# A change to a kernel

A Trainium2 kernel in raw Bass. Each change is traced through the code before it is run; then its result is given, and at the end why.

## The inputs

From the reference program:

~~~python
D_MODEL = 1024
BATCH = 1
SEQ = 512
DEPTH = 2
GRID_W = 64
CTX_LEN = 256
EPS = 1e-6
ROPE_BASE = 10000.0
Q_BLOCK = 128
NEG_INF = -1e30
A_HEADS = 4
A_NOPE = 128
A_ROPE = 64
A_V = 128
A_Q_RANK = 256
A_KV_RANK = 128
B_HEADS = 8
B_KV_HEADS = 2
B_HD = 64
WINDOW = 128
C_HEADS = 4
C_DK = 64
C_DV = 128
C_DECAY_RANK = 16
C_DECAY_TEMP = 16.0
C_CHUNK = 64
D_HEADS = 4
D_KV_HEADS = 2
D_HD = 128
N_BRANCH = 4
BRANCH_W = 512
D_FF = 4 * D_MODEL
A_COLS = A_Q_RANK + A_KV_RANK + A_ROPE
B_COLS = (B_HEADS + 2 * B_KV_HEADS) * B_HD
C_COLS = 2 * C_HEADS * C_DK + 2 * C_HEADS * C_DV + 2 * C_DECAY_RANK
D_COLS = (D_HEADS + 2 * D_KV_HEADS) * D_HD
GATE_COLS = N_BRANCH * D_MODEL
IN_SPLITS = (A_COLS, B_COLS, C_COLS, D_COLS, GATE_COLS)
IN_COLS = A_COLS + B_COLS + C_COLS + D_COLS + GATE_COLS
kernel_name = 'hybrid_parallel_mixer_flow_block'
_drawn_inputs = setup_inputs
def setup_inputs(seed: int = 0) -> dict:
    key = jax.random.key(seed)
    ks = jax.random.split(key, 24)
    f32 = jnp.float32
    L, D = DEPTH, D_MODEL
    def nrm(k, shape, scale):
        return jax.random.normal(k, shape, f32) * scale
    def gain(k, shape):
        return 1.0 + 0.05 * jax.random.normal(k, shape, f32)
    return {
        'x': nrm(ks[0], (BATCH, SEQ, D), 1.0),
        'c': nrm(ks[1], (BATCH, D), 1.0),
        'ctx': nrm(ks[2], (BATCH, CTX_LEN, D), 1.0),
        'c_ctx': nrm(ks[3], (D,), 1.0),
        'ada_w': nrm(ks[4], (L, D, 6 * D), 0.5 * D ** -0.5),
        'ada_b': nrm(ks[5], (L, 6 * D), 0.01),
        'norm1_w': gain(ks[6], (L, D)),
        'norm2_w': gain(ks[7], (L, D)),
        'w_in': nrm(ks[8], (L, D, IN_COLS), D ** -0.5),
        'mla_q_norm_w': gain(ks[9], (L, A_Q_RANK)),
        'mla_w_uq': nrm(ks[10], (L, A_Q_RANK, A_HEADS * (A_NOPE + A_ROPE)), A_Q_RANK ** -0.5),
        'mla_kv_norm_w': gain(ks[11], (L, A_KV_RANK)),
        'mla_w_ukv': nrm(ks[12], (L, A_KV_RANK, A_HEADS * (A_NOPE + A_V)), A_KV_RANK ** -0.5),
        'swa_sink': nrm(ks[13], (L, B_HEADS), 1.0),
        'gla_w_decay': nrm(ks[14], (L, 2, C_DECAY_RANK, C_HEADS * C_DK), C_DECAY_RANK ** -0.5),
        'gla_b_decay': nrm(ks[15], (L, 2, C_HEADS * C_DK), 0.01),
        'gla_norm_w': gain(ks[16], (L, C_DV)),
        'gqa_q_norm_w': gain(ks[17], (L, D_HD)),
        'gqa_k_norm_w': gain(ks[18], (L, D_HD)),
        'w_branch': nrm(ks[19], (L, N_BRANCH, BRANCH_W, D), BRANCH_W ** -0.5),
        'w_o': nrm(ks[20], (L, D, D), D ** -0.5),
        'mlp_w1': nrm(ks[21], (L, D, D_FF), D ** -0.5),
        'mlp_w2': nrm(ks[22], (L, D_FF, D), D_FF ** -0.5),
        'final_norm_w': gain(ks[23], (D,)),
    }
def setup_inputs(seed=0):
    import zlib
    import numpy as np
    out = dict(_drawn_inputs(seed))
    spreads = {}
    factors = {'norm1_w': 3.5,
     'mla_q_norm_w': 8.0,
     'mla_kv_norm_w': 8.0,
     'swa_sink': 64.0,
     'gla_b_decay': 8.0,
     'gla_norm_w': 7.152,
     'gqa_q_norm_w': 8.0,
     'gqa_k_norm_w': 8.0}
    for name, (base, spread) in spreads.items():
        noise = np.random.default_rng([zlib.crc32(name.encode()), seed]).standard_normal(out[name].shape)
        drawn = base * np.exp(spread * noise) if base else spread * noise
        out[name] = __import__('jax').numpy.asarray(drawn.astype(out[name].dtype))
    for name, factor in factors.items():
        out[name] = (out[name] * factor).astype(out[name].dtype)
    return out
~~~

## The kernel

This version passes the check below. Parts that the changes do not touch are left out, as marked.

~~~python
import numpy as np
import concourse.bass as bass
from concourse import mybir
from contextlib import ExitStack, contextmanager
P = 128
D_MODEL, SEQ, CTX, DEPTH, GRID_W = 1024, 512, 256, 2, 64
T = SEQ + CTX
KT = D_MODEL // P
NB, LB = T // P, SEQ // P
EPS, ROPE_BASE, NEG_INF = 1e-6, 10000.0, -1e30
A_HEADS, A_NOPE, A_ROPE, A_V, A_Q_RANK, A_KV_RANK = 4, 128, 64, 128, 256, 128
B_HEADS, B_KV, B_HD, WINDOW = 8, 2, 64, 128
B_GROUP = B_HEADS // B_KV
C_HEADS, C_DK, C_DV, C_RANK, C_TEMP = 4, 64, 128, 16, 16.0
D_HEADS, D_KV, D_HD = 4, 2, 128
N_BRANCH, BRANCH_W, D_FF = 4, 512, 4096
BK = BRANCH_W // P
# ... lines 18 to 22 left out
C_K = C_Q + C_HEADS * C_DK
C_V = C_K + C_HEADS * C_DK
C_R = C_V + C_HEADS * C_DV
C_LR = C_R + C_HEADS * C_DV
# ... lines 27 to 29 left out
BRANCH_INDEX = {"A": 0, "B": 1, "C": 2, "D": 3}
# ... lines 31 to 34 left out
N_GATE = N_BRANCH * KT
MOD_SHIFT1, MOD_SCALE1, MOD_GATE1, MOD_SHIFT2, MOD_SCALE2, MOD_GATE2 = (KT * n for n in range(6))
PROJ = {
    "C": [("r", h) for h in range(4)] + [("misc", 0), ("q", 0), ("q", 1), ("k", 0), ("k", 1)] + [("v", h) for h in range(4)],
    "A": [("ckv", 0), ("cq", 0), ("cq", 1)],
    "B": [("k", 0)] + [("q", j) for j in range(4)] + [("v", 0)],
    "D": [("q", j) for j in range(4)] + [("k", 0), ("k", 1), ("v", 0), ("v", 1)],
# ... lines 42 to 47 stand in the diff
               {"C": LEVEL_GATES + 5 * WHOLE_GATES[1], "A": 2, "B": 5, "D": 3})
FIRST_GATE = [{b: sum(n_gates[a] for a in BRANCHES[:n]) for n, b in enumerate(BRANCHES)} for n_gates in LATER_GATES]
COL, N_COLS = {}, 0
for _name, _n in (("ada_b", ADA_TILES), ("norm1", KT), ("norm2", KT), ("final", KT), ("a_q", 2), ("a_kv", 1),
                  ("c_norm", 1), ("d_q", 1), ("d_k", 1), ("c_bias", C_HEADS), ("sink", B_HEADS)):
# ... lines 53 to 55 left out
    def __init__(self, sem, unit=1, half=False, credit=0):
        self.sem, self.unit, self.half, self.credit = sem, unit, half, credit
# ... lines 58 to 62 left out
    def next(self, sig, n=1):
        if self.turn is None:
            self.taken[sig] = self.taken.get(sig, 0) + n
            return self.taken[sig] * sig.unit + sig.credit
        self.body[sig] = self.body.get(sig, 0) + n
        first = (self.taken.get(sig, 0) + self.body[sig]) * sig.unit + sig.credit
        return self.turn * (self.per_turn(sig) * sig.unit) + first
# ... lines 70 to 92 left out
    def next(self, slot, sig):
        free = self.last(slot)
        self.declared[sig] = self.declared.get(sig, 0) + 1
        self.held[slot] = (sig.sem, self.declared[sig] + sig.credit)
        return free
    def job_before_last(self, counts, x, sig):
        before = self.declared.get(sig, 0) + sig.credit - 1 + x
# ... lines 100 to 102 left out
        for k, slot in enumerate(last_two):
            self.held[slot] = (sig.sem, self.declared[sig] + sig.credit - 1 + k)
def build(nc, w_ada, w8, w_gate, w_merge, xT, cvec, cols_d, small_d, wdec_d, tabs_d, const_d, glamask_d, winmask_d, out):
# ... lines 106 to 108 left out
    with ctx:
# ... lines 110 to 118 left out
        R_X, R_H, R_M, R_Y, R_S = 0, KT, 3 * KT, 4 * KT, 5 * KT
# ... lines 120 to 127 left out
        SS = rows("SS", R_S, N_ROWS - R_S)
        QY = rows("QY", R_Y + BK, BK)
        qq, kk = rows("qq", R_M, C_HEADS), rows("kk", R_M + C_HEADS, C_HEADS)
# ... lines 131 to 188 left out
        slot = [ctx.enter_context(nc.psum_tensor(f"slot{k}", [P, 1024], f32)) for k in range(4)]
# ... lines 190 to 195 left out
        g_kept = nc.dram_tensor("g_kept", [N_GATE, P, T], f32, kind="Internal").ap()
# ... lines 197 to 215 left out
        gate_ready, z_read = sig("gate_ready"), sig("z_read")
# ... lines 217 to 226 left out
        squared, sum_done, ln_read, rstd_ready = sig("squared"), sig("sum_done"), sig("ln_read"), sig("rstd_ready")
# ... lines 228 to 239 left out
        oc_done, oc_read, y_full, sil_ready = sig("oc_done"), sig("oc_read"), sig("y_full"), sig("sil_ready")
# ... lines 241 to 250 left out
        def col(layer, name, k=0):
            return cols[:, layer, COL[name] + k:COL[name] + k + 1]
# ... lines 253 to 258 stand in the diff
            nq = queries(layer) // P
            if branch == "B":
                for g in range(B_KV):
                    for n in range(nq):
                        keys = [m for m in (n - 1, n, n + 1) if 0 <= m < LB] if n < LB else []
                        for j in range(B_GROUP):
                            tiles.append(dict(last=j == B_GROUP - 1, first=j == 0, g=g, j=j, n=n, keys=keys + list(range(LB, NB)),
                                              lat=len(keys), col=j * P, width=B_GROUP * P))
            else:
                for h in range(4):
                    for blocks, keys in ((range(LB), range(NB)), (range(LB, NB), range(LB, NB))):
                        if blocks[0] >= nq:
                            continue
                        for n in blocks:
                            tiles.append(dict(last=n == blocks[-1], first=n == blocks[0], h=h, n=n, keys=list(keys),
                                              col=(n - blocks[0]) * P, width=len(blocks) * P, q0=blocks[0] * P))
            return tiles
        def outputs(branch, layer):
            return C_HEADS if branch == "C" else sum(t["last"] for t in attention_tiles(branch, layer))
# ... lines 278 to 286 left out
        def later_steps(branch, layer, hooks):
            n = LEVEL_GATES if branch == "C" else LATER_GATES[layer][branch]
            steps = [[] for _ in range(hooks)]
# ... lines 290 to 296 left out
        def later_ends(branch, layer, hooks):
            return [[(j, part) for j, part, _, end in step if end == KT] for step in later_steps(branch, layer, hooks)]
# ... lines 299 to 302 left out
        EARLY = next(n for n, (kind, j) in enumerate(PROJ["C"]) if kind == "v")
        EARLY_COPIES = sum(kind != "r" for kind, _ in PROJ["C"][:EARLY])
# ... lines 305 to 308 left out
        SCALE = {"A": (A_NOPE + A_ROPE) ** -0.5, "B": B_HD ** -0.5, "D": D_HD ** -0.5}
        PB = {"A": [XS[:, k, :] for k in range(3)] + [SS[:, 9, :]], "B": [SS[:, 3 + k, :] for k in range(4)], "D": [SS[:, 3 + k, :] for k in range(4)]}
        PT = {"A": at("PT_A", [NB, SEQ], f32, (R_S + 4) * ROW), "B": at("PT_B", [NB, SEQ], f32, (R_S + 7) * ROW)}
        PT["D"] = PT["B"]
# ... lines 313 to 317 left out
        VT = {"C": [XS[:, 4, :], XS[:, 5, :]], "B": [SS[:, 6, :], SS[:, 6, :]], "D": [XS[:, 6, :], XS[:, 7, :]]}
# ... lines 319 to 322 left out
        acc, qi, ki, kit = SS[:, 7, :], SS[:, 8, :], SS[:, 9, :], SS[:, 10, :]
# ... lines 324 to 330 left out
        SQ = {"A": [SS[:, 9, :], SS[:, 10, :]], "D": [SS[:, 0, :], SS[:, 1, :]]}
        RSTD = {"A": [XS[:, 3, :], XS[:, 4, :]], "D": [SS[:, 2, :], SS[:, 3, :]]}
        ROT = {"A": SS[:, 10, :], "B": SS[:, 7, :], "D": SS[:, 11, :]}
        def rotated(branch, kind, j):
            if branch == "B":
                return QT[(1 + j if kind == "q" else 0) % 3]
            return QY[:, j, :] if kind == "q" else KD[:, j, :]
# ... lines 338 to 345 left out
        for sizes, n_gates in zip(SIZES, LATER_GATES):
            for b in BRANCHES:
                sizes += [KT] * (N_PROJ[b] + n_gates[b]) + [BK] * KT
# ... lines 349 to 361 left out
        ADA_STEPS = {"first": [x for x in range(2, 2 * KT) for _ in range(2 if x in (9, 12) else 1)],
# ... lines 363 to 390 left out
        def _(sp):
# ... lines 392 to 410 left out
            def keep_logits(layer, end):
                nonlocal kept
                nq = queries(layer)
                while kept < end:
                    sp.wait_ge(logits_copied.sem, 2 * N_GATE + kept + 1 if layer else 2 * kept + 2)
                    sp.dma_start(g_kept[kept][:, 0:nq], logits_out[:, 0:nq]).then_inc(logits_saved.sem, 16)
                    kept += 1
            def bring_logits(layer, g, x):
# ... lines 419 to 421 left out
                sp.wait_ge(logits_saved.sem, 16 * (layer * N_GATE + g + x + 1))
                if x >= 2:
                    sp.wait_ge(gate_ready.sem, merges - 1)
# ... lines 425 to 432 left out
            for layer in range(DEPTH):
                gate_jobs, kept = [], 0
                for b in BRANCHES:
                    outs += outputs(b, layer)
                    for k in range(N_PROJ[b]):
                        keep_logits(layer, sum(j <= jobs - 4 for j in gate_jobs))
# ... lines 439 to 441 left out
                    for j in range(LATER_GATES[layer][b]):
                        keep_logits(layer, sum(j <= jobs - 4 for j in gate_jobs))
                        gate_jobs.append(jobs)
                        weights(w_gate[layer * N_GATE + len(gate_jobs) - 1], KT)
                        if j > 0:
                            ada_tile(layer, len(gate_jobs) - 2)
                    first = BRANCHES.index(b) * KT
                    for x in range(KT + 1):
                        keep_logits(layer, sum(j <= jobs - 4 for j in gate_jobs))
                        if x < KT:
# ... lines 452 to 461 stand in the diff
            for k in range(KT):
                sp.wait_ge(out_ready.sem, k + 1)
# ... lines 464 to 466 left out
        def _(pool):
# ... lines 468 to 473 left out
            def tables(b, layer):
                if b == "C":
                    pool.dma_start(tab[64:64 + 2 * C_RANK, 0:C_HEADS * P], wdec_d[layer]).then_inc(tab_in.sem, 16)
                else:
                    pool.dma_start(tab[:, :], tabs_d[1 if b == "D" else 0]).then_inc(tab_in.sem, 16)
                if b == "A":
                    pool.dma_start(w_small[:, :], small_d[layer]).then_inc(small_in.sem, 16)
            for layer in range(DEPTH):
# ... lines 482 to 489 left out
                tables("C", layer)
                for b, after in zip(BRANCHES, BRANCHES[1:] + "M"):
                    if b == "C":
                        pool.wait_ge(copied.sem, w.next(copied, COPIES["C"] + (OTHER_COPIES if layer else 0)))
                        for h in range(C_HEADS):
                            for n, m in enumerate(LEVELS):
# ... lines 496 to 501 left out
                                pool.wait_ge(e_ready.sem, w.next(e_ready))
                                pool.tensor_tensor(ks[level_buffer(n)][:, 0:nq], kk[:, h, 0:nq], ee[level_buffer(n)][:, 0:nq], ALU.mult).then_inc(k_ready.sem, 1)
# ... lines 504 to 509 stand in the diff
                            for side in range(2):
                                pool.dma_start(cs_kept[side], cs[:, side * KT:(side + 1) * KT]).then_inc(cs_saved.sem, 16)
                    else:
                        if layer == 0:
                            pool.wait_ge(cs_saved.sem, w.next(cs_saved, 2))
                            rows_in = cs_kept.rearrange("s p k -> s (p k)").unsqueeze(0).to_broadcast([P, 2, D_MODEL])
# ... lines 516 to 522 stand in the diff
                if layer < DEPTH - 1:
                    modulation_tiles((layer + 1) * ADA_TILES)
        @block.tensor
        def _(pe):
# ... lines 527 to 554 left out
            def last_job(x_high, x_low, n, release, hold_last=False):
                p = jobs[0] % 2
                w_high, w_low = weights()
                (lo, mid, _), (_, hi, _) = halves(n)
# ... lines 559 to 579 left out
            def last_sum(n):
                _, (mid, hi, _) = halves(n)
# ... lines 582 to 598 left out
            def two_jobs(x_high, x_low, n, release, per_k, between={}, pieces=None):
# ... lines 600 to 608 left out
                elif n == pieces[-1][2]:
                    steps = [(k, [(bank, *part) for bank, part in enumerate((a, b) for a, b, _ in halves(n)) if lo <= part[0] and part[1] <= hi])
                             for k, lo, hi, _ in pieces]
                else:
                    steps = [(k, ((0, lo, hi),)) for k, lo, hi, _ in pieces if hi <= n]
# ... lines 614 to 707 left out
            def last_column():
                mm(later_cols, mod_g_t[(N_GATE - 1) % 2][:, :], sel).then_inc(column_ready.sem, 1)
# ... lines 710 to 725 left out
            def rotate_within(n):
                def within():
                    pe.wait_ge(copied.sem, slots.declared[copied] - 1)
                    rotate(1 + 2 * ((n - 1) % 2), rotated("B", *PROJ["B"][n - 1]))
# ... lines 730 to 735 left out
            def project(branch, nq):
                plan = PROJ[branch]
                for n in range(len(plan) + 1):
# ... lines 739 to 767 left out
                    elif branch == "D":
                        pe.wait_ge(squared.sem, w.next(squared))
                        ones_sum(beside, SQ["D"][(n - 1) % 2], nq if kind == "q" else T, ln_read).then_inc(sum_done.sem, 1)
                    elif branch == "A":
                        pe.wait_ge(squared.sem, w.next(squared))
                        if kind == "cq":
                            ones_sum(1, SQ["A"][1 - j], nq, ln_read, j == 0, j == 1).then_inc(sum_done.sem, 1)
                        else:
                            ones_sum(3, SQ["A"][0], T, ln_read).then_inc(sum_done.sem, 1)
# ... lines 777 to 779 left out
            def branch_c(layer, nq):
                nc_q = nq // P
                pe.wait_ge(copied.sem, w.next(copied, COPIES["C"] - EARLY_COPIES))
                chain_begins()
                steps = later_steps("C", layer, C_HEADS * (len(LEVELS) + 1))
                def output(h):
                    pe.wait_ge(state_ready.sem, w.next(state_ready))
                    pe.wait_ge(lvl_read.sem, w.next(lvl_read, len(LEVELS)))
                    pe.wait_ge(*slots.next("c1", oc_read))
# ... lines 789 to 793 left out
                    pe.wait_ge(squared.sem, w.next(squared))
# ... lines 795 to 847 left out
            def branch_a(nq):
# ... lines 849 to 867 left out
                for n, (kind, h) in enumerate(order):
# ... lines 869 to 876 left out
                    if n in (2, 3):
                        pe.wait_ge(copied.sem, w.next(copied, N_PROJ["A"] + A_HEADS + NB + 1 if n == 2 else 1))
# ... lines 879 to 1008 left out
            for layer in range(DEPTH):
# ... lines 1010 to 1017 left out
                for b in BRANCHES:
# ... lines 1019 to 1028 left out
                    if b in "BD":
                        pe.wait_ge(copied.sem, w.next(copied, COPIES[b] - (b == "B")))
                        pe.wait_ge(roped.sem, w.next(roped, sum(kind != "v" for kind, _ in PROJ[b])))
# ... lines 1032 to 1039 left out
        def _(act):
# ... lines 1041 to 1067 left out
            def rsqrt(src, n, dim, rstd, sums_to_take=1):
                act.wait_ge(sum_done.sem, w.next(sum_done, sums_to_take))
                act.activation(rstd[:, 0:n], src[:, 0:n], ACT.Ln, scale=1.0 / dim, bias=epsc[:, 0:1]).then_inc(ln_read.sem, 1)
                act.wait_ge(ln_read.sem, w.next(ln_read))
                act.activation(rstd[:, 0:n], rstd[:, 0:n], ACT.Exp, scale=-0.5).then_inc(rstd_ready.sem, 1)
# ... lines 1073 to 1109 left out
            def first_norm(n, gain, shift_at):
                act.wait_ge(part_summed.sem, w.next(part_summed))
                rsqrt(slot[1], n, D_MODEL, tmp[:, 2, :])
# ... lines 1113 to 1123 left out
            def norm(n, shift_at, updated, wave=False):
                _, (mid, end, _) = halves(n)
                def rstd_of(half):
                    lo, hi, _ = halves(n)[half]
# ... lines 1128 to 1166 left out
            def decays(layer, h):
                act.wait_ge(z_done.sem, w.next(z_done))
                done(act.activation(diff[0][:, 0:T], decay_slot(h)[:, 0:T], ACT.Abs, bias=col(layer, "c_bias", h)))
                done(act.activation(diff[0][:, 0:T], diff[0][:, 0:T], ACT.Exp, scale=-1.0))
                act.activation(diff[0][:, 0:T], diff[0][:, 0:T], ACT.Ln, bias=1.0).then_inc(abs_ready.sem, 1)
            def project(branch, layer, nq, context_parts=None):
                plan = PROJ[branch]
                def copy_out(n, kind, j, s):
                    nn = nq if kind in ("r", "q", "cq") else T
                    if kind == "r":
                        act.activation(QY[:, j, 0:nn], s[:, 0:nn], ACT.Sigmoid).then_inc(sil_ready.sem, 1)
                    elif kind == "misc":
                        act.activation(misc, s[:, 0:T], ACT.Copy).then_inc(copied.sem, 1)
                    elif branch == "C" and kind in "qk":
# ... lines 1181 to 1188 left out
                    elif branch == "A":
                        act.activation(SQ["A"][n % 2][:, 0:nn], s[:, 0:nn], ACT.Square).then_inc(squared.sem, 1)
# ... lines 1191 to 1195 left out
                    else:
                        act.activation(SQ["D"][n % 2][:, 0:nn], s[:, 0:nn], ACT.Square).then_inc(squared.sem, 1)
                        act.activation(QY[:, j, 0:nn] if kind == "q" else KD[:, j, 0:nn], s[:, 0:nn], ACT.Copy).then_inc(copied.sem, 1)
                def split_into_high(kind, j):
# ... lines 1200 to 1209 left out
                    if (kind, j) == PROJ["B"][-2]:
# ... lines 1211 to 1214 left out
                if branch == "C":
                    act.preload_act_table(ACT.Sigmoid)
                for n in range(len(plan) + 1):
                    if n < len(plan):
# ... lines 1219 to 1223 left out
                        if branch == "C" and n == 1 and context_parts is not None:
                            context_parts()
                    if branch == "C" and n == EARLY:
# ... lines 1227 to 1236 left out
                    elif branch == "A" and kind == "ckv":
                        rsqrt(slot[3], T, A_KV_RANK, RSTD["A"][1], 1)
                    elif branch == "D":
                        if n > 2:
                            act.wait_ge(normed.sem, w.next(normed))
                        rsqrt(slot[beside], nq if kind == "q" else T, D_HD, RSTD["D"][(n - 1) % 2])
                if branch == "B":
                    act.wait_ge(split_low.sem, w.next(split_low, B_SPLITS - 2))
                if branch == "A":
                    rsqrt(slot[1], nq, A_Q_RANK, RSTD["A"][0], 2)
                if branch == "D":
                    act.wait_ge(normed.sem, w.next(normed, 2))
            def branch_c(layer, nq):
                f, b = slice(0, C_DK), slice(C_DK, P)
                hooks = len(LEVELS) + 1
                ends = later_ends("C", layer, C_HEADS * hooks)
                def gates_out(h, n):
                    for j, part in ends[h * hooks + n]:
# ... lines 1255 to 1264 stand in the diff
                def levels_over():
                    act.wait_ge(q_ready.sem, w.next(q_ready, 2))
                    act.wait_ge(k_ready.sem, w.next(k_ready, 2))
                for h in range(C_HEADS):
# ... lines 1269 to 1272 left out
                    act.activation(ee[0][b, 0:T], diff[0][b, 0:T], ACT.Exp, scale=1.0 / C_TEMP)
                    act.activation(ee[1][f, 0:T], diff[0][f, 0:T], ACT.Exp, scale=1.0 / C_TEMP)
# ... lines 1275 to 1281 stand in the diff
                            act.wait_ge(inter_qk.sem, w.next(inter_qk))
                        if n >= 2:
                            act.wait_ge(q_ready.sem, w.next(q_ready))
# ... lines 1285 to 1287 left out
                        d = diff[level_buffer(n)][:, 0:nq].rearrange("p (b s) -> p b s", s=2 * m)
                        e = ee[level_buffer(n)][:, 0:nq].rearrange("p (b s) -> p b s", s=2 * m)
                        act.activation(e[:, :, 0:m], d[:, :, 0:m], ACT.Exp, scale=-1.0 / C_TEMP)
# ... lines 1291 to 1296 stand in the diff
                            act.activation(kit, slot[0][:, 0:T], ACT.Copy).then_inc(kt_copied.sem, 1)
                            for i in range(1, WHOLE_GATES[layer]):
                                whole_out(layer, i, True)
# ... lines 1300 to 1304 left out
                            ins.then_inc(acc_first.sem, 1)
                    gates_out(h, hooks - 3)
                    gates_out(h, hooks - 2)
# ... lines 1308 to 1314 stand in the diff
                for i in range(WHOLE_GATES[layer]):
                    whole_out(layer, i, i + 1 < WHOLE_GATES[layer])
            def branch_a(layer, nq):
# ... lines 1318 to 1328 left out
                for h in range(A_HEADS):
                    act.wait_ge(proj_done.sem, w.next(proj_done))
                    act.activation(QY[:, h, 0:nq], slot[2 * (h % 2)][:, 0:nq], ACT.Copy).then_inc(copied.sem, 1)
# ... lines 1332 to 1341 left out
            def attention(branch, layer):
# ... lines 1343 to 1346 left out
                for i in range(len(tiles) + LAG + 2):
# ... lines 1348 to 1352 left out
                    if LAG < i <= len(tiles) + LAG:
                        tile = tiles[i - LAG - 1]
                        for lo, hi in key_units(tile):
                            act.wait_ge(prob_t.sem, w.next(prob_t))
                            act.activation(PT[branch][:, lo:hi, tile["col"]:tile["col"] + P],
# ... lines 1358 to 1362 left out
                    if i < len(tiles):
# ... lines 1364 to 1367 left out
                        if branch == "B":
                            head = tile["g"] * B_GROUP + tile["j"]
                            act.activation(sink_e[:, s:s + 1], col(layer, "sink", head), ACT.Exp, bias=negmax[:, s:s + 1])
# ... lines 1371 to 1377 left out
            def merge(branch, nq):
                act.preload_act_table(ACT.Sigmoid)
                for x in range(KT):
# ... lines 1381 to 1386 left out
                    act.activation(tmp[:, p, 0:nq], logits_in[x % 2][:, 0:nq], ACT.Sigmoid).then_inc(gate_ready.sem, 1)
# ... lines 1388 to 1448 left out
            for layer in range(DEPTH):
# ... lines 1450 to 1461 left out
                for b in BRANCHES:
                    project(b, layer, nq, context_parts)
                    if b == "C":
                        branch_c(layer, nq)
                    if b == "A":
                        branch_a(layer, nq)
                    if b != "C":
# ... lines 1469 to 1482 left out
        def _(dve):
# ... lines 1484 to 1505 left out
            def last_column():
                dve.wait_ge(column_ready.sem, w.next(column_ready))
                dve.tensor_copy(mod[:, ADA_FIRST + N_GATE - 1, :], later_cols).then_inc(column_read.sem, 1)
                dve.wait_ge(column_read.sem, w.next(column_read, N_GATE))
# ... lines 1510 to 1530 left out
            def norm(n, gain, shift_at, second_half, wave=False):
# ... lines 1532 to 1539 left out
                def scale(i):
# ... lines 1541 to 1545 left out
                    dve.scalar_tensor_tensor(out=norm_row(k)[:, lo:hi], in0=X[:, k, lo:hi], scalar=gain[:, k, side:side + 1],
                                             in1=tmp[:, 2, lo:hi], op0=ALU.mult, op1=ALU.mult).then_inc(scaled.sem, 1)
# ... lines 1548 to 1579 left out
            def last_norm(n, layer, second_half):
                for i, (lo, hi, _) in enumerate(halves(n)):
# ... lines 1582 to 1584 left out
                    dve.scalar_tensor_tensor(out=M[:, 0, lo:hi], in0=X[:, 0, lo:hi], scalar=col(layer, "final", 0), in1=tmp[:, 2, lo:hi],
                                             op0=ALU.mult, op1=ALU.mult).then_inc(half_own.sem if i == 0 else out_ready.sem, 1)
                for k in range(1, KT):
                    dve.scalar_tensor_tensor(out=M[:, k, 0:n], in0=X[:, k, 0:n], scalar=col(layer, "final", k), in1=tmp[:, 2, 0:n],
                                             op0=ALU.mult, op1=ALU.mult).then_inc(out_ready.sem, 1)
            def last_half(k, where, gate_at, n, half):
                lo, hi, side = halves(n)[half]
                return dve.scalar_tensor_tensor(out=X[:, k, lo:hi], in0=slot[where][:, half * SEQ:half * SEQ + hi - lo],
                                                scalar=mod[:, gate_at + k, side:side + 1], in1=X[:, k, lo:hi], op0=ALU.mult, op1=ALU.add)
# ... lines 1594 to 1602 left out
            def first_norm(layer):
# ... lines 1604 to 1607 left out
                def piece_columns(c):
# ... lines 1609 to 1618 left out
                    dve.tensor_tensor(gain1[:, two, :], gain1[:, two, :], nw, ALU.mult).then_inc(gain_ready.sem, 1)
                def scale(k):
                    if k >= 2:
                        low_part(k - 2, T)
                    dve.tensor_tensor(tmp[:, k % 2, 0:T], X[:, k, 0:T], tmp[:, 2, 0:T], ALU.mult).then_inc(scaled.sem, 1)
# ... lines 1624 to 1641 left out
            def rope(row, rotated_at, t, parts=P, src=None):
# ... lines 1643 to 1645 left out
                dve.tensor_tensor(t[r, 0:SEQ], rotated_at[r, 0:SEQ], sin_t[r, :], ALU.mult).then_inc(rot_read.sem, 1)
                done(dve.tensor_tensor(row[r, 0:SEQ], src[r, 0:SEQ], cos_t[r, :], ALU.mult))
                dve.wait_ge(rot_read.sem, w.next(rot_read))
                dve.tensor_tensor(row[r, 0:SEQ], row[r, 0:SEQ], t[r, 0:SEQ], ALU.add).then_inc(roped.sem, 1)
            def decay_sums(layer, h):
                f, b = slice(0, C_DK), slice(C_DK, P)
                dve.wait_ge(abs_ready.sem, w.next(abs_ready))
                dve.tensor_scalar(la, decay_slot(h)[:, 0:T], col(layer, "c_bias", h), 0.0, ALU.add, ALU.min).then_inc(la_read.sem, 1)
# ... lines 1654 to 1658 left out
                for c in range(NB):
                    ins = dve.tensor_tensor_scan(cx[:, c, 1:P], ones[:, 0:P - 1], lc[:, c, 0:P - 1], 0.0, ALU.mult, ALU.add)
# ... lines 1661 to 1667 left out
            def project(branch, layer, nq, context_parts=None):
                plan = PROJ[branch]
                for n in range(len(plan) + 1):
                    if n < len(plan):
# ... lines 1672 to 1674 left out
                        if kind == "r":
                            dve.wait_ge(sil_ready.sem, w.next(sil_ready))
                            dve.tensor_tensor(QY[:, j, 0:nq], slot[2 * p][:, 0:nq], QY[:, j, 0:nq], ALU.mult).then_inc(r_read.sem, 1)
                        if branch == "C" and n == 1 and context_parts is not None:
                            context_parts()
                    if branch == "C" and n == EARLY:
                        decay_sums(layer, 0)
                    if n > 0 and branch == "D" and plan[n - 1][0] in "qk":
                        kind, j = plan[n - 1]
                        nn = nq if kind == "q" else T
                        row = QY[:, j, 0:nn] if kind == "q" else KD[:, j, 0:nn]
                        dve.wait_ge(rstd_ready.sem, w.next(rstd_ready))
                        dve.scalar_tensor_tensor(out=row, in0=row, scalar=col(layer, "d_" + kind), in1=RSTD["D"][(n - 1) % 2][:, 0:nn],
                                                 op0=ALU.mult, op1=ALU.mult).then_inc(normed.sem, 1)
                    if branch == "D" and n >= 2 and plan[n - 2][0] in "qk":
                        rope(rotated(branch, *plan[n - 2]), slot[1 + 2 * (n % 2)], ROT[branch])
                        dve.wait_ge(roped.sem, w.next(roped))
            def rope_and_split(nq, n):
                rope(rotated("B", *PROJ["B"][n]), slot[1 + 2 * (n % 2)], ROT["B"])
                dve.wait_ge(roped.sem, w.next(roped))
                split_into_low(nq, *PROJ["B"][n])
# ... lines 1696 to 1708 left out
            def branch_c(layer, nq):
                f, b = slice(0, C_DK), slice(C_DK, P)
                dve.wait_ge(copied.sem, w.next(copied, COPIES["C"] + (OTHER_COPIES if layer else 0)))
                dve.wait_ge(r_read.sem, w.next(r_read, 4))
                hooks = len(LEVELS) + 1
                ends = later_ends("C", layer, C_HEADS * hooks)
# ... lines 1715 to 1722 left out
                        for j, part in ends[h * hooks + n]:
                            later_low(part == last_part(layer))
# ... lines 1725 to 1736 stand in the diff
                    dve.tensor_tensor(Yl[:, h, 0:nq], QY[:, h, 0:nq], Yh[:, h, 0:nq].bitcast(f32), ALU.subtract).then_inc(y_low.sem, 1)
                for h in range(C_HEADS):
# ... lines 1739 to 1760 left out
                    dve.wait_ge(inter_e.sem, w.next(inter_e))
                    dve.tensor_tensor(ki, kk[:, h, :], ee[1], ALU.mult)
# ... lines 1763 to 1770 stand in the diff
                    def state_step(step):
                        for part, order in orders:
# ... lines 1773 to 1775 left out
                            else:
                                ins = dve.scalar_tensor_tensor(out=state[part, dst, :], in0=state[part, src, :], scalar=dec[part, src:src + 1],
                                                               in1=ds[part, src, :], op0=ALU.mult, op1=ALU.add)
                        return ins
                    for n, m in enumerate(LEVELS):
# ... lines 1781 to 1792 left out
                        q3 = qs[level_buffer(n)][:, 0:nq].rearrange("p (b s) -> p b s", s=2 * m)
                        e3 = ee[level_buffer(n)][:, 0:nq].rearrange("p (b s) -> p b s", s=2 * m)
                        s3 = qq[:, h, 0:nq].rearrange("p (b s) -> p b s", s=2 * m)
# ... lines 1796 to 1801 stand in the diff
                            gates_out(h, 0)
                        if n == 2:
                            dve.wait_ge(ds_done.sem, w.next(ds_done))
# ... lines 1805 to 1814 left out
                    if h + 1 < C_HEADS:
                        decay_sums(layer, h + 1)
                    gates_out(h, hooks - 1)
                    overlay(len(LEVELS))
                    gates_low(h, hooks - 2)
# ... lines 1820 to 1826 stand in the diff
            def branch_a(layer, nq):
                dve.wait_ge(rstd_ready.sem, w.next(rstd_ready))
                dve.scalar_tensor_tensor(out=XS[:, 2, :], in0=XS[:, 2, :], scalar=col(layer, "a_kv"), in1=RSTD["A"][1],
                                         op0=ALU.mult, op1=ALU.mult).then_inc(normed.sem, 1)
                dve.wait_ge(rstd_ready.sem, w.next(rstd_ready))
                for k in range(2):
                    dve.scalar_tensor_tensor(out=XS[:, k, 0:nq], in0=XS[:, k, 0:nq], scalar=col(layer, "a_q", k), in1=RSTD["A"][0][:, 0:nq],
                                             op0=ALU.mult, op1=ALU.mult).then_inc(normed.sem, 1)
                rope(KR, ROTATED_A[0], ROT["A"], A_ROPE, src=misc)
# ... lines 1836 to 1839 left out
                for j in range(2):
                    rope(QR[:, j, :], ROTATED_A[1 - j], ROT["A"])
# ... lines 1842 to 1852 left out
            def attention(branch, layer):
# ... lines 1854 to 1856 left out
                for i in range(len(tiles) + LAG + 2):
# ... lines 1858 to 1860 left out
                    if i < len(tiles):
# ... lines 1862 to 1866 left out
                        if branch == "B":
                            head = tile["g"] * B_GROUP + tile["j"]
                            ins = dve.tensor_scalar(negmax[:, s:s + 1], rowmax[:, s:s + 1], -SCALE[branch], nsink[:, head:head + 1], ALU.mult, ALU.min)
                        else:
                            ins = dve.tensor_scalar(negmax[:, s:s + 1], rowmax[:, s:s + 1], -SCALE[branch], None, ALU.mult)
                        ins.then_inc(max_ready.sem, 1)
                    if 1 <= i <= len(tiles):
# ... lines 1874 to 1881 left out
                        dve.tensor_scalar(pb, pb, recip[:, s:s + 1], None, ALU.mult).then_inc(prob_ready.sem, 1)
                    for j, part in over:
                        later_low(part == last_part(layer) and j + 1 < LATER_GATES[layer][branch])
                    if i - 1 > LAG and tiles[i - LAG - 2]["last"]:
                        dve.wait_ge(y_high.sem, w.next(y_high))
                        for (lo_, ps), (hi_, _) in zip(output_parts(branch, tiles[i - LAG - 2], Yl), output_parts(branch, tiles[i - LAG - 2], Yh)):
                            ins = dve.tensor_tensor(lo_, ps, hi_.bitcast(f32), ALU.subtract)
                        ins.then_inc(y_low.sem, 1)
            def ada_product(t, loop):
# ... lines 1891 to 1896 left out
                dve.tensor_tensor(ada_prod[t % 2][:, 0:n, :], cs_rows[:, 0:n, :], tile, ALU.mult).then_inc(ada_read.sem, 1)
            def modulation_ready(layer, first, end, gain, name, scale_at):
# ... lines 1899 to 1902 left out
                dve.tensor_tensor(gain[:, :, :], gain[:, :, :], nw, ALU.mult).then_inc(gain_ready.sem, 1)
            def merge(branch, layer, nq):
                for x in range(KT):
# ... lines 1906 to 1912 left out
                    dve.wait_ge(gate_ready.sem, w.next(gate_ready))
                    dve.wait_ge(job_done.sem, w.next(job_done))
                    g, z, m = tmp[:, p, 0:nq], slot[2 * p][:, 0:nq], M[:, x, 0:nq]
                    if branch == BRANCHES[0]:
                        dve.tensor_tensor(m, g, z, ALU.mult).then_inc(z_read.sem, 1)
                    else:
                        t = tmp[:, 2 + p, 0:nq]
                        dve.tensor_tensor(t, g, z, ALU.mult).then_inc(z_read.sem, 1)
# ... lines 1921 to 1932 left out
            def mlp(nq, layer):
                n = jobs[0] % N_JOBS
                ada = layer < DEPTH - 1
                def group(first_tile, loop):
# ... lines 1937 to 1942 left out
                    for x in range(2 * KT):
# ... lines 1944 to 1963 left out
                        if x < KT:
                            dve.wait_ge(relu_ready.sem, w.next(relu_ready))
                            dve.tensor_tensor(in_banks(tmp[:, 2 + p, 0:nq], first, x, nq), hidden_out(p, first, x, nq),
                                              in_banks(tmp[:, p, 0:nq], first, x, nq), ALU.mult).then_inc(ff_read.sem, 1)
# ... lines 1968 to 1989 left out
            def add_to_x(k, where, gate_at, n):
                for lo, hi, side in sides(n):
                    ins = dve.scalar_tensor_tensor(out=X[:, k, lo:hi], in0=slot[where][:, lo:hi], scalar=mod[:, gate_at + k, side:side + 1],
                                                   in1=X[:, k, lo:hi], op0=ALU.mult, op1=ALU.add)
# ... lines 1994 to 2003 left out
            dve.tensor_tensor(cs_wide[:, :, 0:2], cs[:, :].rearrange("p (k s) -> p k s", s=2), cv[:, :].rearrange("p (k s) -> p k s", s=2),
                              ALU.mult).then_inc(cs_ready.sem, 1)
            for layer in range(DEPTH):
                nq = queries(layer)
                sinks = cols[:, layer, COL["sink"]:COL["sink"] + B_HEADS]
                dve.tensor_scalar(nsink[:, :], sinks, -1.0, None, ALU.mult).then_inc(nsink_ready.sem, 1)
# ... lines 2010 to 2021 left out
                for b in BRANCHES:
# ... lines 2023 to 2025 left out
                    if b == "C":
# ... lines 2027 to 2029 left out
                    if b == "A":
                        branch_a(layer, nq)
                    if b != "C":
# ... lines 2033 to 2071 left out
def kernel(x, c, ctx, c_ctx, ada_w, ada_b, norm1_w, norm2_w, w_in, mla_q_norm_w, mla_w_uq, mla_kv_norm_w, mla_w_ukv,
# ... lines 2073 to 2084 left out
    for l in range(DEPTH):
# ... lines 2086 to 2108 left out
        per = lambda a: a.reshape(-1, P).T
# ... lines 2110 to 2142 left out
~~~

## The check

Each version is built for the chip and then run in the instruction-level simulator with its race detector on. The run must end, and the outputs must be finite and agree with the reference within bounds. A version can fail by a data race, a semaphore race, a deadlock, NaN or inf, wrong values, a read of memory that it has not written, or a refusal by the build. The simulator fills memory that was never written with NaN and refuses most reads of bytes that still belong to an earlier tile. The race detector takes semaphore waits and drains, with what follows from them, as order. Queue order serves between TensorE's matmuls and transposes, except in the row-tile case below; on another engine it does not order a compute instruction's write after an earlier compute instruction's read, whatever the distance. It also counts as data races, when nothing orders them, two engines on one PSUM bank and 32-partition quadrant, reads included; two matmuls from different row tiles of one tiling mode into one bank and quadrant; and two Pool instructions in which different Q7 cores both read or both write the same 16 partitions, the cores being counted from each operand's start partition. A wait on an engine's compute instruction covers its earlier compute instructions. Most reads of SBUF or PSUM bytes last written under another tensor's name are refused, padding included.

## Change 1, to the kernel above

~~~diff
--- before.py
+++ after.py
@@ -42,6 +42,7 @@
 }
 FIRST_PIECES = KT // 2
 X_PIECES = 4
+GATES_FIRST = 3
 N_PROJ = {b: len(PROJ[b]) for b in BRANCHES}
 LEVEL_GATES, WHOLE_GATES = 12, (1, 2)
 LATER_GATES = ({"C": LEVEL_GATES + 5 * WHOLE_GATES[0], "A": 3, "B": 8, "D": 4},
@@ -253,6 +254,7 @@
         COPIES = {b: sum({"r": 0, "v": 2}.get(kind, 1) for kind, _ in PROJ[b]) for b in BRANCHES}
         B_SPLITS = sum(kind != "v" for kind, _ in PROJ["B"])
         COPIES["A"] += A_HEADS + A_HEADS // 2 + A_HEADS + NB
+        OTHER_SQUARES = N_PROJ["A"] + sum(kind != "v" for kind, _ in PROJ["D"])
         OTHER_COPIES = sum(COPIES[b] for b in BRANCHES[1:])
         def attention_tiles(branch, layer):
             tiles = []
@@ -452,10 +454,13 @@
                             weights(w_merge[layer * N_GATE + first + x], BK)
                         if x == 0:
                             ada_tile(layer, len(gate_jobs) - 1)
+                        if x == 1:
+                            keep_logits(layer, len(gate_jobs) - 1)
                         if x >= 1:
-                            keep_logits(layer, len(gate_jobs))
                             bring_logits(layer, first, x - 1)
                             merges += 1
+                        if x == 1:
+                            keep_logits(layer, len(gate_jobs))
                 for k in range(KT + 2 * FF_GROUPS * KT):
                     weights(w8[at8], KT)
                     at8 += 1
@@ -504,6 +509,7 @@
                         pool.wait_ge(lvl_done.sem, w.next(lvl_done, 2))
                     pool.wait_ge(y_low.sem, w.next(y_low, outputs(b, layer)))
                     if after != "M":
+                        pool.wait_ge(gate_ready.sem, w.next(gate_ready, GATES_FIRST if b == "C" else KT))
                         tables(after, layer)
                         if layer == 0 and b == "C":
                             pool.wait_ge(cs_packed.sem, w.next(cs_packed))
@@ -516,7 +522,7 @@
                             pool.dma_start(cs_rows[:, :, :], rows_in).then_inc(cs_back.sem, 16)
                         per = KT // X_PIECES
                         for c in range(X_PIECES):
-                            pool.wait_ge(gate_ready.sem, w.next(gate_ready, N_GATE - KT + per if c == 0 else per))
+                            pool.wait_ge(gate_ready.sem, w.next(gate_ready, KT - GATES_FIRST + per if c == 0 else per))
                             piece = slice(c * per, (c + 1) * per)
                             src = xT if layer == 0 else x_kept
                             pool.dma_start(X[:, piece, 0:nq], src[:, piece, 0:nq]).then_inc(x_in[c].sem, 16)
@@ -1255,10 +1261,9 @@
                         later_out(layer, part)
                         later_high(part == last_part(layer))
                 later_begins()
-                def norm_factors():
+                def output_squares():
                     act.wait_ge(oc_done.sem, w.next(oc_done))
                     act.activation(kit[:, 0:nq], slot[1][:, 0:nq], ACT.Square).then_inc(squared.sem, 1)
-                    rsqrt(slot[0], nq, C_DV, kit)
                 def output_high(h):
                     act.wait_ge(y_full.sem, w.next(y_full))
                     act.activation(Yh[:, h, 0:nq], QY[:, h, 0:nq], ACT.Copy).then_inc(y_high.sem, 1)
@@ -1275,7 +1280,7 @@
                     act.activation(ee[1][b, 0:T], cumy[b, 0:T], ACT.Exp, scale=1.0 / C_TEMP)
                     act.activation(dec[:, :], tot[:, :], ACT.Exp, scale=1.0 / C_TEMP).then_inc(inter_e.sem, 1)
                     if h > 0:
-                        norm_factors()
+                        output_squares()
                         act.wait_ge(lvl_done.sem, w.next(lvl_done, len(LEVELS)))
                     for n, m in enumerate(LEVELS):
                         if n == 0:
@@ -1291,6 +1296,7 @@
                         act.activation(e[:, :, m:2 * m], d[:, :, m:2 * m], ACT.Exp, scale=1.0 / C_TEMP).then_inc(e_ready.sem, 1)
                         if n == 0:
                             if h > 0:
+                                rsqrt(slot[0], nq, C_DV, kit)
                                 output_high(h - 1)
                             whole_out(layer, 0, True)
                             act.wait_ge(kt_done.sem, w.next(kt_done))
@@ -1308,7 +1314,8 @@
                     if h + 1 < C_HEADS:
                         decays(layer, h + 1)
                     gates_out(h, hooks - 1)
-                norm_factors()
+                output_squares()
+                rsqrt(slot[0], nq, C_DV, kit)
                 act.wait_ge(lvl_done.sem, w.next(lvl_done, len(LEVELS)))
                 levels_over()
                 output_high(C_HEADS - 1)
@@ -1725,12 +1732,14 @@
                 def whole_out(more=True):
                     later_out(layer, last_part(layer))
                     later_low(more)
-                def readout(h):
+                def gated_output(h):
+                    dve.wait_ge(squared.sem, w.next(squared, 1 + (OTHER_SQUARES if layer and h == 0 else 0)))
+                    dve.scalar_tensor_tensor(out=QY[:, h, 0:nq], in0=slot[1][:, 0:nq], scalar=col(layer, "c_norm"), in1=QY[:, h, 0:nq],
+                                             op0=ALU.mult, op1=ALU.mult).then_inc(oc_read.sem, 1)
+                def normed_output(h):
+                    dve.wait_ge(oc_read.sem, w.next(oc_read))
                     dve.wait_ge(rstd_ready.sem, w.next(rstd_ready))
-                    dve.tensor_tensor(kit[:, 0:nq], slot[1][:, 0:nq], kit[:, 0:nq], ALU.mult).then_inc(oc_read.sem, 1)
-                    dve.wait_ge(oc_read.sem, w.next(oc_read))
-                    dve.scalar_tensor_tensor(out=QY[:, h, 0:nq], in0=kit[:, 0:nq], scalar=col(layer, "c_norm"), in1=QY[:, h, 0:nq],
-                                             op0=ALU.mult, op1=ALU.mult).then_inc(y_full.sem, 1)
+                    dve.tensor_tensor(QY[:, h, 0:nq], QY[:, h, 0:nq], kit[:, 0:nq], ALU.mult).then_inc(y_full.sem, 1)
                 def output_low(h):
                     dve.wait_ge(y_full.sem, w.next(y_full))
                     dve.wait_ge(y_high.sem, w.next(y_high))
@@ -1763,8 +1772,6 @@
                     if h > 0:
                         dve.wait_ge(oc_done.sem, w.next(oc_done))
                     dve.tensor_tensor(qi[:, 0:nq], qq[:, h, 0:nq], ee[0][:, 0:nq], ALU.mult).then_inc(inter_qk.sem, 1)
-                    if h > 0:
-                        readout(h - 1)
                     ds = slot[1][:, 0:T].rearrange("p (b s) -> p b s", s=P)
                     orders = ((f, [LB + c for c in range(NB - LB)] + list(range(LB))),
                               (b, [NB - 1 - c for c in range(NB)]))
@@ -1796,6 +1803,8 @@
                         dve.tensor_tensor(q3[f, :, m:2 * m], s3[f, :, m:2 * m], e3[f, :, m:2 * m], ALU.mult)
                         dve.tensor_tensor(q3[b, :, 0:m], s3[b, :, 0:m], e3[b, :, 0:m], ALU.mult).then_inc(q_ready.sem, 1)
                         if n == 0 and h > 0:
+                            gated_output(h - 1)
+                            normed_output(h - 1)
                             output_low(h - 1)
                         if n == 1:
                             dve.wait_ge(lvl_done.sem, w.next(lvl_done))
@@ -1820,7 +1829,8 @@
                     dve.wait_ge(lvl_read.sem, w.next(lvl_read))
                 gates_low(C_HEADS, -1)
                 dve.wait_ge(oc_done.sem, w.next(oc_done))
-                readout(C_HEADS - 1)
+                gated_output(C_HEADS - 1)
+                normed_output(C_HEADS - 1)
                 output_low(C_HEADS - 1)
                 for i in range(WHOLE_GATES[layer]):
                     whole_out(i + 1 < WHOLE_GATES[layer])
~~~

### Trace

1. The diff, hunk by hunk.
 - `GATES_FIRST = 3` and `OTHER_SQUARES = N_PROJ["A"] + (D's non-v jobs)` are new constants.
 - SP at `x == 1`: `keep_logits(len - 1)`, then `bring_logits(first, 0)`, then `keep_logits(len)`. It touches g_kept, logits_out, logits_in, logits_saved.
 - Pool adds a wait on gate_ready before `tables(after, layer)`. The first X-piece wait shrinks.
 - ACT: `norm_factors` is split. The Square into kit keeps its place, and `rsqrt(slot[0], nq, C_DV, kit)` moves behind level 0's `e_ready`.
 - DVE: `readout` becomes `gated_output` (slot[1] × c_norm × QY into QY, oc_read) and `normed_output` (QY × kit, y_full). Both move from before the levels to level 0 after `q_ready`.

2. Pool counts. The old waits per layer are N_GATE - KT + per = 32 - 8 + 2 = 26, then 28, 30, 32. The new ones are 3 (C), 3 + 8 = 11 (A), 11 + 8 = 19 (B), then 19 + (8 - 3 + 2) = 26, 28, 30, 32. The per-layer total is 32 again, so layer 1 begins at 32 and asks 35, 43, 51, 58. The values 3, 11 and 19 are the third gates of merges C, A and B.

3. Can Pool's new wait close a cycle? The third gate of merge C needs the logits from SP, the tmp row freed by DVE's z_read, and the merge job. On the printed lines none of these takes the tables for A, which are first needed by branch A's rope. Pool also sends out cs_kept later in layer 0. Its printed reader is Pool's own `w.next(cs_saved, 2)` in the last branch. Whether DVE waits on cs_saved is in omitted lines. No cycle shows in the printed code.

4. SP counts. In layer 0 LATER_GATES is C 17, A 3, B 8, D 4, giving len 17, 20, 28, 32. In layer 1 it is 22, 2, 5, 3, giving 22, 24, 29, 32. `bring_logits(layer, first, 0)` needs first + 1 saved: 1, 9, 17, 25. With len - 1 kept there are at least 16, 19, 27, 31 in layer 0 and 21, 23, 28, 31 in layer 1, so every wanted row has been sent. At x = 8 in D the wait is for row 32, and the last keep was issued at x = 1.

5. Does bringing row 0 before the last keep hang or mix increments? The last gate's copy into logits_out can need only the save of the gate before it, which SP has already issued. Bring 0's wait for 25 × 16 in D, for instance, lies well below the last DMA's increments of 31 × 16 to 32 × 16. A later full count is therefore not stood in for by a partial one. The new exposure is logits_in[0] being written before the last gate is copied. Its address and the remaining waits of `bring_logits` are omitted, while `outs += outputs(b, layer)` shows that SP tracks the branch's outputs. This stays unproven either way.

6. Square and the gated read of slot[1]. ACT reads slot[1] for the Square and then increments squared. DVE now reads slot[1] without the rstd_ready wait that used to cover this. The Trainium skill's PSUM page says that two engines on one bank and quadrant collide even when both read, so the order matters. `gated_output` waits for squared, which increments on the Square's completion.
 - Layer 0 asks for 1, 2, 3, 4.
 - OTHER_SQUARES = 3 + (4 q + 2 k) = 9. Layer 1, head 0 asks for 4 + 1 + 9 = 14. The printed increments are 4 (C) + 3 (A) + 6 (D) + 1 = 14, then 15, 16, 17.
 - If a norm also raised squared, 14 would come too early. The norm bodies are omitted, and `first_norm` shows its own signal, part_summed.
 The count agrees with every printed producer.

7. kit over one head, h = 1. ACT waits oc_done (PE's earlier reads of kit are over) and writes the squares into kit. PE waits squared and sums into slot[0]. ACT waits lvl_done and inter_qk, computes the level 0 exponents, then runs `rsqrt`: it waits sum_done, Ln rewrites kit, Exp follows after ln_read, and rstd_ready rises. DVE's `normed_output` waits rstd_ready, reads kit and raises y_full. ACT's `output_high(0)` waits y_full before `act.activation(kit, slot[0][:, 0:T], ACT.Copy)`. So the overwrite of kit by the transposed k is ordered after DVE's read. `gated_output` does not touch kit at all.

8. QY over the same head. `gated_output` writes QY[:, 0]; `normed_output` waits oc_read before rereading it, which the Trainium skill's Vector page requires for a read after write on one engine. `output_high` and `output_low` wait y_full. The gate factor was ready through `r_read`. Operands are legal: one PSUM input in the first instruction, SBUF only in the second. Algebraically (oc · c_norm · r) · rstd equals (oc · rstd) · c_norm · r, and all stay fp32 with moderate size.

9. Does the later oc_read starve PE? PE needs it through `slots.next("c1", oc_read)` before the state products into slot[1]. DVE reaches `gated_output` after inter_qk, e_ready of level 0 and q_ready. ACT's e_ready needs the previous head's lvl_done and inter_qk, and inter_qk needs oc_done and inter_e. None of these printed waits needs ds. DVE asks for ds_done only at n == 2 and level 0's lvl_done at n == 1, both after the gated read. ACT waits kt_done only after rsqrt and output_high.

10. oc_read used to imply rstd_ready and hence ln_read; now it does not. Could PE overwrite slot[0] with the k transpose before Ln has read the sum? The old inter_qk came before `readout`, so it never implied ln_read, and the transpose needs a wait of its own. Other printed sums hand ln_read to `ones_sum` as the slot's release. C's call and the transpose's wait are omitted. A transpose resting on oc_read alone would race, but nothing printed shows that.

11. Last head. ACT: output_squares, rsqrt, lvl_done, output_high(3). DVE: oc_done, squared, gated, rstd_ready, normed, output_low. The order matches on both sides. The next writers of kit's row, SQ["A"] on ACT and ROT["A"] on DVE, come after each engine's y_full wait.

12. Weighing. The counts of gate_ready, squared and logits_saved close, and no printed wait forms a cycle. What remains are omitted waits: slot[0]'s release in branch C and the region of logits_in[0], each a possible data race. The riskiest new access is DVE's read of slot[1] beside ACT's Square, closed by `dve.wait_ge(squared.sem, ...)` with 14 for layer 1's first head. The forecast is a pass.

Verdict before the run: it passes the check (chance of passing: 72 in 100).

### Result

The version passed the check. It also gave the right result on a Trainium2 chip.

## Why change 1 passed

A near version failed with a data race:

~~~text
PsumBankConflict: PSUM bank conflict (core 0): Activation READ(slot1) and the earlier DVE READ(slot1) both use PSUM bank 2, partitions 0-31, and nothing orders them: the earlier instruction is DVE instruction #344 and engine Activation is only synchronized with DVE instructions through #342.
[cut]
~~~

From that version to this one:

~~~diff
--- before.py
+++ after.py
@@ -255,4 +255,5 @@
         B_SPLITS = sum(kind != "v" for kind, _ in PROJ["B"])
         COPIES["A"] += A_HEADS + A_HEADS // 2 + A_HEADS + NB
+        OTHER_SQUARES = N_PROJ["A"] + sum(kind != "v" for kind, _ in PROJ["D"])
         OTHER_COPIES = sum(COPIES[b] for b in BRANCHES[1:])
         def attention_tiles(branch, layer):
@@ -1733,4 +1734,5 @@
                     later_low(more)
                 def gated_output(h):
+                    dve.wait_ge(squared.sem, w.next(squared, 1 + (OTHER_SQUARES if layer and h == 0 else 0)))
                     dve.scalar_tensor_tensor(out=QY[:, h, 0:nq], in0=slot[1][:, 0:nq], scalar=col(layer, "c_norm"), in1=QY[:, h, 0:nq],
                                              op0=ALU.mult, op1=ALU.mult).then_inc(oc_read.sem, 1)
~~~

The delicate point is slot[1]. ACT squares it in `act.activation(kit[:, 0:nq], slot[1][:, 0:nq], ACT.Square).then_inc(squared.sem, 1)`, and DVE now reads the same bank in `gated_output` without first taking rstd_ready, which used to imply that the Square was done. What holds the version is `dve.wait_ge(squared.sem, ...)`.

Its counts fit the printed producers: 1 to 4 in layer 0, then 4 + 9 + 1 = 14, and 15 to 17, where OTHER_SQUARES is 3 for A plus 6 for D.

The near version lacks only that wait and its constant. Its message names Activation READ(slot1) and the earlier DVE READ(slot1) in bank 2, partitions 0-31, with ACT synchronized only through DVE #342 and the read at #344. The likely site is the last head. There both engines merely wait oc_done. Inside the head loop, level 0's `e_ready` is issued on ACT after the Square, and DVE multiplies by that exponent, so the read there is likely ordered already (DVE's own wait is left out).

The rule, from the check and the PSUM page alike, is that two engines on one bank and quadrant conflict even when both only read. The page measured wrong data from such reads on trn2; the near version on a chip is not run.

The trace in hindsight. The forecast was right. Step 6 decided it: it asked for an order between two reads and recounted squared to 14. Step 11 lists the last head's waits but does not mark it as the place where the squared wait alone separates the reads. Steps 5 and 10 rested on left-out lines: the remaining waits of `bring_logits`, the address of logits_in[0], and the release of slot[0] before the k transpose. Step 3 also left DVE's use of cs_saved open. The pass settles these doubts for the checker; the chip run shows a right result, not an order on every schedule.

To carry over. When a PSUM read is moved ahead of a wait that had ordered it after another engine's read of the same bank, check for a direct wait on that other read, above all at the last trip outside the loop, and count the signal's other producers between layers.
